# A change to a kernel

A Trainium2 kernel in raw Bass. Each change is traced through the code before it is run; then its result is given, and at the end why.

## The inputs

From the reference program:

~~~python
D_MODEL = 2048
BATCH = 1
SEQ = 256
DEPTH = 1
CHUNK = 64
N_META = 16
LEAD_PAD = CHUNK - N_META
Q_BLOCK = 128
MIX_WIDTH = D_MODEL
RET_WIDTH = MIX_WIDTH // 2
MLA_WIDTH = MIX_WIDTH - RET_WIDTH
RET_HEADS = 8
RET_HEAD_DIM = RET_WIDTH // RET_HEADS
MLA_HEADS = 8
MLA_V_DIM = MLA_WIDTH // MLA_HEADS
MLA_NOPE_DIM = 128
MLA_ROPE_DIM = 64
Q_LORA = 512
KV_LORA = 256
MLA_QK_DIM = MLA_NOPE_DIM + MLA_ROPE_DIM
D_FF = 4 * D_MODEL
ROPE_BASE = 10000.0
EPS = 1e-6
IN_SIZES = [RET_WIDTH, RET_WIDTH, RET_WIDTH, RET_WIDTH, Q_LORA, KV_LORA, MLA_ROPE_DIM]
IN_WIDTH = int(sum(IN_SIZES))
IN_SPLITS = [int(v) for v in np.cumsum(IN_SIZES)[:-1]]
kernel_name = "hymba_retention_mla_streaming_block"
_drawn_inputs = setup_inputs
def setup_inputs(seed: int = 0) -> dict:
    key = jax.random.key(seed)
    ks = jax.random.split(key, 16)
    f32 = jnp.float32
    def w(k, shape, fan_in):
        return jax.random.normal(k, shape, f32) * (fan_in ** -0.5)
    def gain(k, shape):
        return 1.0 + 0.02 * jax.random.normal(k, shape, f32)
    return {
        "x": jax.random.normal(ks[0], (BATCH, SEQ, D_MODEL), f32),
        "meta_tokens": jax.random.normal(ks[1], (N_META, D_MODEL), f32),
        "norm_mix_g": gain(ks[2], (DEPTH, D_MODEL)),
        "w_in": w(ks[3], (DEPTH, D_MODEL, IN_WIDTH), D_MODEL),
        "ret_out_g": gain(ks[4], (DEPTH, RET_WIDTH)),
        "q_norm_g": gain(ks[5], (DEPTH, Q_LORA)),
        "w_uq": w(ks[6], (DEPTH, Q_LORA, MLA_HEADS * MLA_QK_DIM), Q_LORA),
        "kv_norm_g": gain(ks[7], (DEPTH, KV_LORA)),
        "w_uk": w(ks[8], (DEPTH, KV_LORA, MLA_HEADS * MLA_NOPE_DIM), KV_LORA),
        "w_uv": w(ks[9], (DEPTH, KV_LORA, MLA_HEADS * MLA_V_DIM), KV_LORA),
        "mla_out_g": gain(ks[10], (DEPTH, MLA_WIDTH)),
        "w_o": w(ks[11], (DEPTH, MIX_WIDTH, D_MODEL), MIX_WIDTH),
        "norm_mlp_g": gain(ks[12], (DEPTH, D_MODEL)),
        "w_up": w(ks[13], (DEPTH, D_MODEL, D_FF), D_MODEL),
        "w_down": w(ks[14], (DEPTH, D_FF, D_MODEL), D_FF),
        "final_norm_g": gain(ks[15], (D_MODEL,)),
    }
def setup_inputs(seed=0):
    import zlib
    import numpy as np
    out = dict(_drawn_inputs(seed))
    spreads = {}
    factors = {'ret_out_g': 8.0,
     'q_norm_g': 4.841,
     'kv_norm_g': 3.386,
     'mla_out_g': 4.997,
     'norm_mlp_g': 3.66,
     'final_norm_g': 2.751}
    for name, (base, spread) in spreads.items():
        noise = np.random.default_rng([zlib.crc32(name.encode()), seed]).standard_normal(out[name].shape)
        drawn = base * np.exp(spread * noise) if base else spread * noise
        out[name] = __import__('jax').numpy.asarray(drawn.astype(out[name].dtype))
    for name, factor in factors.items():
        out[name] = (out[name] * factor).astype(out[name].dtype)
    return out
~~~

## The kernel

This version passes the check below. Parts that the changes do not touch are left out, as marked.

~~~python
from contextlib import ExitStack
import numpy as np
import concourse.bass as bass
from concourse import mybir
F32 = mybir.dt.float32
F32R = mybir.dt.float32r
ALU = mybir.AluOpType
ACT = mybir.ActivationFunctionType
AX = mybir.AxisListType
P = 128
D = 2048
FRAMES = 256
# ... lines 13 to 21 left out
KT = D // P
W = KT * P
# ... lines 24 to 28 left out
CHUNK_OF = {name: c for c, name in enumerate(PLAN)}
BLOCK_OF = {name: b for b, name in enumerate(n for n in PLAN if n[0] not in "VM")}
HALF_OF = {name: w for w, name in enumerate(n for n in PLAN if n[0] in ("cq", "q", "gate"))}
# ... lines 32 to 35 left out
SEGS = 4
SEG = DFF // P // SEGS
TILES = FRAMES // P
GROUP = 512
GROUPS = D // GROUP
PER_CHUNK = W // GROUP
HALF_D = SEG // 2
C_SEG = SEG + 2 * HALF_D
C_END = C_MLP + SEGS * C_SEG
RAWS_MLP = 3
PAIRS = 4
QUADS = 2
PLAIN = QUADS * PER_CHUNK
MIX = [("pair", 0), ("first", 0), ("pair", 1), ("second", 0), ("pair", 2), ("first", 1), ("pair", 3), ("second", 1)]
TAIL_MIX = [("quad", q) for _ in range(2) for q in range(SEG // PER_CHUNK)]
assert HALF_D == len(MIX) == len(TAIL_MIX)
def down_mix(s):
    return MIX + (MIX if s < SEGS - 1 else TAIL_MIX)
MIXES = 2 * SEGS - 1
PAIR_CHUNKS = [C_MLP + s * C_SEG + SEG + d for s in range(SEGS) for d, (kind, _) in enumerate(down_mix(s)) if kind == "pair"]
PAIR_OF = {c: i for i, c in enumerate(PAIR_CHUNKS)}
READ_ORDER = ("p2", "p6", "p1", "p7", "p5", "p4", "p3")
STEPS = 7
WO_ORDER = [*range(HEADS - 1), *range(HEADS, 2 * HEADS), HEADS - 1]
# ... lines 60 to 65 stand in the diff
K_END = 2437
G_MIX, G_Q, G_KV, G_RET, G_MLA, G_MLP, G_FIN = 0, 16, 20, 22, 30, 38, 54
G_END = 70
VALUE_TILES = ((0, P), (P, P), (2 * P, 2 * META))
Q0K, Q1K = META + P, TOK
SCORES = Q0K + Q1K
D_B, D_C, D_END = FRAMES, FRAMES + 192, 512
EVENTS = """hi_ready lo_ready chunk_used acc_read half_b
# ... lines 74 to 81 left out
x_back wo_res ht_ps ht gfin m_hi m_lo h_sq h_ss h_ss_ps h_sd h_rstd
up_r up_sq up_hi up_lo s_sum s_hi s_lo t_31 t_2 t_4 t_hi t_lo t_used p_read p8_read merged
dn_ps dn_h fin_ss fin_g fin_pre fin_sd fin_rstd fin_act fin_dve stored
gains_landed consts_landed table_in
w_0a w_0b w_0c w_1a w_1c part_hi part_lo""".split()
def hymba_block(nc, w_in, w_o, w_up, w_down, x_all, x_frames, gains_in, consts_in, gfin_in, out):
    ctx = ExitStack()
    with ctx:
        sem = {n: ctx.enter_context(nc.semaphore(n)) for n in EVENTS}
# ... lines 91 to 95 left out
        def place(name, shape, dt=F32):
            t = nc.alloc_sbuf_tensor_at(name, [P] + shape, dt, offset=here[0])
            size = 4
            for n in shape:
                size *= n
            here[0] += (size + 31) // 32 * 32
            return t
# ... lines 103 to 123 left out
        res = place("res", [TILES, D])
# ... lines 125 to 176 left out
        assert here[0] <= res_at + TILES * D * 4
# ... lines 178 to 188 left out
        assert here[0] <= res_at + TILES * D * 4
        here[0] = xs_at
        gfin = place("gfin", [D])
# ... lines 192 to 196 left out
        t_raw = place("t_raw", [3 * GROUP])
        kept_at = here[0]
        kept = [place("kept0", [7, GROUP]), place("kept1", [5, GROUP])]
        assert here[0] <= res_at
        here[0] = kept_at + 7 * GROUP * 4
        act_x = place("act_x", [PAIRS, 2 * FRAMES], F32R)
        here[0] = at + RAWS_MLP * W * 4
        t_hi = place("t_hi", [3 * GROUP], F32R)
        kept_p5 = place("kept_p5", [GROUP])
        assert here[0] <= at + RAWS * W * 4
        here[0] = consts_at + K_DIST * 4
        t_lo = place("t_lo", [3 * GROUP], F32R)
        kept_p4 = place("kept_p4", [GROUP])
        assert here[0] <= consts_at + K_EPS * 4
        KEPT = {"p1": 0, "p6": 1, "p2": 2, "p3": 3, "p7": 4, "p5": 5, "p4": 6}
# ... lines 212 to 218 stand in the diff
        here[0] = rv_at
        sq_hi = place("sq_hi", [FRAMES], F32R)
        here[0] = sq_at
        sq_lo = place("sq_lo", [FRAMES], F32R)
        def bank(name):
            return ctx.enter_context(nc.psum_tensor(name, [P, 512], F32))
        acc = [bank(f"acc{i}") for i in range(2)]
        ps_qn, ps_qr, ps_kn, ps_v, ps_x, ps_y = (bank(n) for n in ("ps_qn", "ps_qr", "ps_kn", "ps_v", "ps_x", "ps_y"))
        turned = (ps_qn, ps_qr)
        prod = {"p1": ps_qr, "p2": ps_kn, "p3": ps_v, "p4": acc[1], "p5": ps_x, "p6": ps_qn, "p7": acc[0], "p8": ps_y}
        tail_acc = {2: (ps_kn, ps_qn), 3: (ps_qr, ps_x)}
# ... lines 230 to 240 left out
        v_banks = (ps_qn, ps_qr, ps_kn, ps_v, ps_x, ps_y)
# ... lines 242 to 256 left out
        def halves(t, c, part):
            return t[c % 2][:, part * W // 2:(part + 1) * W // 2]
        def raw_half(c, part):
            return raw[raw_of(c)][:, part * W // 2:(part + 1) * W // 2]
        block = ctx.enter_context(nc.Block())
        @block.sync
        def _(sp):
            def load(src, c, more=0):
                if c >= RAWS:
                    before = c - (RAWS_MLP if c >= C_MLP + RAWS_MLP else RAWS)
                    sp.wait_ge(sem["lo_ready"], 2 * before + 2 + 2 * more)
                    if before in PAIR_OF:
                        sp.wait_ge(sem["t_4"], PAIR_OF[before] + 1)
                sp.dma_start(raw[raw_of(c)][:], src).then_inc(raw_landed[raw_of(c)], 16)
            def piece(c, a, b, landed):
                sp.dma_start(raw[c][:, a * P:b * P], w_in[c, :, a * P:b * P]).then_inc(landed, 16)
            def x_load(n):
                a, b = X_PARTS[n]
                sp.dma_start(x_in[:, a:b, :], x_all[:, a:b, :]).then_inc(x_part[n], 16)
# ... lines 276 to 288 left out
            sp.dma_start(consts[:], consts_in).then_inc(sem["consts_landed"], 16)
            load(w_in[6], 6)
            load(w_in[7], 7)
            with sp.Fori(1, C_WO // 4 - 1) as i:
# ... lines 293 to 296 left out
            sp.wait_ge(sem["mla_o_ps"], HEADS)
            sp.wait_ge(sem["ret_o_ps"], HEADS)
            sp.dma_start(h_res[:], x_frames).then_inc(sem["x_back"], 16)
            with sp.Fori(1, KT // 4) as i:
                for j in range(4):
                    load(w_o[4 * i + j], C_WO + j, 4 * i)
            for s in range(SEGS):
                c0 = C_MLP + s * C_SEG
                for j in range(SEG):
                    load(w_up[SEG * s + j], c0 + j)
                for d in range(2 * HALF_D):
                    load(w_down[2 * HALF_D * s + d], c0 + SEG + d)
                    if s == SEGS - 1 and d == HALF_D:
                        sp.wait_ge(sem["chunk_used"], 2 * (c0 + SEG))
                        sp.dma_start(gfin[:], gfin_in).then_inc(sem["gfin"], 16)
# ... lines 312 to 319 stand in the diff
        @block.tensor
        def _(pe):
            def mm(o, l, m, start=True, stop=True):
                return pe.matmul(o, l, m, start=start, stop=stop)
            def wide(c, b, wide_of, hi_of, more=0, bmore=0, first=True, last=True, span=(0, KT), ready=None, late=False):
                a = acc[b % 2]
                for n in range(*span):
                    k = n
                    if n % 8 == 0:
                        pe.wait_ge(sem["lo_ready"], 2 * c + n // 8 + 1 + 2 * more)
                    if n == 0 and first and b >= 2:
# ... lines 331 to 333 left out
                    wh = hi[c % 2][:, k * P:k * P + P]
                    wl = lo[c % 2][:, k * P:k * P + P]
                    end = last and n == KT - 1
                    if end:
                        mm(a[:, FRAMES:], wl, hi_of(k), False, False)
                    m = mm(a[:].rearrange("p (a t) -> p a t", a=2), wh, wide_of(k), first and n == 0, end)
                    if not end:
                        m = mm(a[:, FRAMES:], wl, hi_of(k), False, False)
                    if n % 8 == 7 and not (late and n == 7):
                        m.then_inc(sem["chunk_used"], 2 if late else 1)
# ... lines 344 to 349 left out
            def narrow_step(c, k, b):
                a = acc[b % 2][:, 0:TOK]
                wh = hi[c % 2][:, k * P:k * P + P]
                wl = lo[c % 2][:, k * P:k * P + P]
                mm(a, wl, xs[:, k, 0:TOK], k == 0, False)
                mm(a, wh, xs[:, k, TOK:], False, False)
                return mm(a, wh, xs[:, k, 0:TOK], False, k == KT - 1)
            def narrow(name, ready=None):
                c, b = CHUNK_OF[name], BLOCK_OF[name]
                for k in range(KT):
# ... lines 360 to 366 left out
                    if k % 8 == 7:
                        m.then_inc(sem["chunk_used"], 1)
            def first_pair():
                for n, (c, k0, k1) in enumerate(PIECES):
# ... lines 371 to 375 left out
                    if c == 0 and k1 == 8:
                        m.then_inc(sem["chunk_used"], 1)
                for c in range(2):
                    pe.wait_ge(sem["lo_ready"], 2 * c + 2)
                    for k in range(8, KT):
# ... lines 381 to 383 left out
                        if c == 1 and k == 8:
                            m.then_inc(sem["chunk_used"], 1)
                    m.then_inc(sem["chunk_used"], 1)
            def frames(name, ready=None):
                wide(CHUNK_OF[name], BLOCK_OF[name], x_wide, x_hi, ready=ready)
            def latent(o, c, col, m_hi, m_lo, first, last):
                wh, wl = hi[c % 2][:, col:col + P], lo[c % 2][:, col:col + P]
                mm(o, wl, m_hi, first, False)
                mm(o, wh, m_lo, False, False)
                return mm(o, wh, m_hi, False, last)
            def mla_queries_keys(p):
# ... lines 395 to 403 left out
                m.then_inc(sem["chunk_used"], 1)
# ... lines 405 to 411 left out
                for j in range(2):
# ... lines 413 to 415 left out
                    m.then_inc(*((sem["kn_ps"], 1) if j == 0 else (sem["chunk_used"], 1)))
            def mla_all_values():
# ... lines 418 to 421 left out
                for g in range(2):
                    for t0, tn in VALUE_TILES:
                        if n == 2:
                            pe.wait_ge(sem["kv_lo"], 1 + KVL // P)
                        if n == 3:
                            pe.wait_ge(sem["kv_var"], 1)
                            pe.wait_ge(sem["cq_sum"], QL // P)
                            for t in range(TILES):
                                m = mm(cq_col[:, t:t + 1], cq_ss[:, t * P:t * P + P], ones[:, 0:1])
# ... lines 431 to 433 left out
                        for k in range(KVL // P):
# ... lines 435 to 439 left out
                            col = slice(k * 2 * GROUP + g * GROUP, k * 2 * GROUP + (g + 1) * GROUP)
                            mm(o, s_hi, hi[c % 2][:, col], k == 0, False)
                            mm(o, s_hi, lo[c % 2][:, col], False, False)
                            m = mm(o, s_lo, hi[c % 2][:, col], False, k == KVL // P - 1)
                            if n == 5 and k == 0:
                                m.then_inc(sem["chunk_used"], 1)
                        n += 1
                        m.then_inc(*((sem["v_ps"], 1) if n < 6 else (sem["chunk_used"], 1)))
            def mla_scores(h):
# ... lines 449 to 454 left out
                for n, (c0, keys) in enumerate(((0, Q0K), (Q0K, Q1K))):
# ... lines 456 to 458 left out
                    mm(o, qn[:, 1, q], kn[:, j, 0, 0:keys], True, False)
                    mm(o, qn[:, 0, q], kn[:, j, 1, 0:keys], False, False)
                    mm(o, qrs[:, j, r_], krs[:, j, 1, 0:keys], False, False)
                    mm(o, qn[:, 0, q], kn[:, j, 0, 0:keys], False, False)
                    m = mm(o, qrs[:, j, r_], krs[:, j, 0, 0:keys], False, True)
                m.then_inc(sem["mla_s_ps"], 1)
            def mla_turn(h):
                pe.wait_ge(sem["mla_p"], 4 * h + 4)
                for n, c0 in enumerate((0, Q0K)):
# ... lines 468 to 470 left out
            def mla_values(h):
# ... lines 472 to 476 left out
                mm(ps_qn[:, 0:FRAMES], v_all[:, 0, col], pt_f[:, 0:FRAMES], True, False)
                mm(ps_qn[:, P:FRAMES], v_all[:, 1, col], pt_f[:, FRAMES:], False, False)
                late = ps_qn[:, 0:FRAMES].rearrange("p (n t) -> p n t", n=2)[:, :, CHUNK:]
                mm(late, v_all[0:2 * META, 2, col], pt_m[0:2 * META, :].rearrange("p (n t) -> p n t", n=2), False,
                   True).then_inc(sem["mla_o_ps"], 1)
            def ret_scores(g):
# ... lines 483 to 489 left out
                mm(ps_x[:, 0:D_B], rk[:, 0:P], rq[:])
                mm(ps_x[:, D_B:D_C], rk[:, P:2 * P], rq[:, CHUNK:])
                mm(ps_x[0:META, D_C:], rk[:, 2 * P:], rq[:, 3 * CHUNK:]).then_inc(sem["ret_s_ps"], 1)
                pe.transpose(ps_y[:, 0:P], rv[:, 0:P], ident)
                pe.transpose(ps_y[:, P:2 * P], rv[:, P:2 * P], ident)
                pe.transpose(ps_y[0:META, 2 * P:3 * P], rv[:, 2 * P:], ident).then_inc(sem["ret_y_ps"], 1)
            def ret_values(g):
# ... lines 497 to 501 left out
                mm(ps_qr[:, 0:FRAMES], ret_v[:, 0:P], ret_s[:, 0:D_B], True, False)
                mm(ps_qr[:, CHUNK:FRAMES], ret_v[:, P:2 * P], ret_s[:, D_B:D_C], False, False)
                mm(ps_qr[:, 3 * CHUNK:FRAMES], ret_v[0:META, 2 * P:], ret_s[0:META, D_C:], False,
                   True).then_inc(sem["ret_o_ps"], 1)
            def ret_var(g):
# ... lines 507 to 509 left out
                mm(ps_y[:, 0:FRAMES], ones_r[:], sq_lo[:], True, False)
                mm(ps_y[:, 0:FRAMES], ones_r[:], sq_hi[:], False, True).then_inc(sem["var_ps"], 1)
# ... lines 512 to 516 left out
            mm(ps_x[:, 0:TOK], ones, x_sq[:, 0, :]).then_inc(sem["ss_x_ps"], 1)
            for n in range(TILES):
                mm(ps_y[:, n:n + 1], x_sq[:, 0, META + n * P:META + n * P + P], ones[:, 0:1])
            pe.wait_ge(sem["kv_sum"], 1)
            mm(ps_v[:, 0:TOK], ones, kv_sq[:, 0, :]).then_inc(sem["ss_k_ps"], 1)
# ... lines 522 to 526 left out
            def mla_total():
                pe.wait_ge(sem["mla_ss"], HEADS)
                mm(ps_kn[:, 0:FRAMES], ones, sum_sq[:]).then_inc(sem["mla_ss_ps"], 1)
# ... lines 530 to 573 left out
            def turn(j):
                pe.wait_ge(sem["acc_read"], B_WO + j + 1)
                if j % 4 == 0 and j:
                    pe.wait_ge(sem["ht"], TILES * (j // 4))
                for t in range(TILES):
# ... lines 579 to 585 left out
            def act_of(s, n, t):
                if n < PLAIN:
                    tile = act_p[:, n, :]
                elif s == SEGS - 1 and n % 2 == 0:
                    tile = act_x[:, (n - PLAIN) // 2, :]
                elif n % 2:
                    tile = act_p[:, PLAIN + (n - PLAIN) // 2, :]
                else:
                    assert t == 0
                    i = (n - PLAIN) // 2
# ... lines 596 to 604 stand in the diff
                mix, first, last = 2 * s + g, i == 0, i == PAIRS - 1
                p, a, b = PAIR_OF[c], PLAIN + 2 * i, PLAIN + 2 * i + 1
                def mixed_act(n):
                    return act_w[:, i, 0, (1 + n) * P:(2 + n) * P], act_w[:, i, 1, (1 + n) * P:(2 + n) * P]
                def mixed_weight(n):
                    return t_hi[:, n * GROUP:(n + 1) * GROUP], t_lo[:, n * GROUP:(n + 1) * GROUP]
                pe.wait_ge(sem["lo_ready"], 2 * c + 1)
                pe.wait_ge(sem["up_lo"], SEG * s + b + 1)
# ... lines 613 to 643 stand in the diff
            for s in range(SEGS):
                c0, b0 = C_MLP + s * C_SEG, B_MLP + s * SEG
                def m_parts(k):
                    pe.wait_ge(sem["m_lo"], k + 1)
                if s:
                    pe.wait_ge(sem["p_read"], STEPS * 2 * s - 1)
                for j in range(SEG):
                    wide(c0 + j, b0 + j, x_wide, x_hi, ready=m_parts if s == 0 and j == 0 else None)
                    if s == 0 and j == 0:
                        turn(KT - 1)
                        pe.wait_ge(sem["h_ss"], KT)
                        mm(ps_x[:, 0:FRAMES], ones, sum_sq[:]).then_inc(sem["h_ss_ps"], 1)
                cd = c0 + SEG
                if s == 0:
                    pe.wait_ge(sem["ht"], TILES * KT // 4)
                    pe.wait_ge(sem["h_sd"], 1)
                mixes = down_mix(s)
                for d in range(2 * HALF_D if s < SEGS - 1 else HALF_D):
# ... lines 662 to 665 left out
                    elif kind == "first":
                        quad_chunk(s, c, n, (prod["p2"], prod["p4"]), (False, False), (False, False))
                    else:
                        if n == 0 and 2 * s + g:
                            pe.wait_ge(sem["p8_read"], 2 * s + g)
                        quad_chunk(s, c, n, (prod["p3"], prod["p8"]), (False, n == 0), (n == QUADS - 1, n == QUADS - 1))
            cd = C_END - HALF_D
            quads = SEG // PER_CHUNK
            pe.wait_ge(sem["up_lo"], SEGS * SEG)
            for n, g in enumerate((2, 3)):
# ... lines 676 to 689 stand in the diff
            def copy(o, i):
                return act.activation(o, i, ACT.Copy)
            def split_hi(c, part, more=0):
                if c >= C_END:
                    return
                if part == 0:
                    act.wait_ge(raw_landed[raw_of(c)], 16 * landings(c) + 4 * more)
                act.wait_ge(sem["chunk_used"], 2 * (c - 2) + part + 1 + 2 * more)
                if c in PAIR_OF and part == 1:
                    act.wait_ge(sem["t_2"], PAIR_OF[c] + 1)
                copy(halves(hi, c, part), raw_half(c, part)).then_inc(sem["hi_ready"], 1)
                if c in PAIR_OF and part == 1:
                    act.wait_ge(sem["t_4"], PAIR_OF[c] + 1)
                    act.wait_ge(sem["t_used"], PAIR_OF[c])
                    copy(t_hi[:], t_raw[:]).then_inc(sem["t_hi"], 1)
            def b_copy(c, w, more=0):
                act.wait_ge(sem["chunk_used"], 2 * c + 2 + 2 * more)
# ... lines 707 to 727 left out
            def x_square(n):
                act.activation(x_sq[:, 4 * n:4 * n + 4, :], x_in[:, 4 * n:4 * n + 4, :],
                               ACT.Square).then_inc(sem["ssx"], 1)
# ... lines 731 to 752 left out
            act.activation(kv_sq[:], ckv[:], ACT.Square).then_inc(sem["kv_sq"], 1)
            def wide_of(name):
                wide_block(CHUNK_OF[name], BLOCK_OF[name], HALF_OF[name])
            def cq_round(k):
                act.wait_ge(sem["acc_read"], BLOCK_OF["cq", k] + 1)
                act.activation(cq_sq[:, k, :], cq[:, k, :], ACT.Square).then_inc(sem["cq_sq"], 1)
# ... lines 759 to 764 left out
            act.activation(rx_sd[:], ps_x[:, 0:TOK], ACT.Sqrt, bias=eps, scale=1.0 / D).then_inc(sem["rx_sd"], 1)
            wide_of(("cq", 2))
            act.wait_ge(sem["kv_var"], 1)
            act.activation(kv_f[:], kv_var[:], ACT.Sqrt, bias=eps, scale=1.0 / KVL).then_inc(sem["kv_sd"], 1)
# ... lines 769 to 775 left out
            def crossed(name, plain, swapped_):
                c, a = CHUNK_OF[name], acc[BLOCK_OF[name] % 2]
                split_hi(c + 2, 0)
                act.wait_ge(sem["chunk_used"], 2 * c + 2)
# ... lines 780 to 788 left out
            act.activation(fq[:], fq_x[:], ACT.Sqrt, scale=float(NOPE + ROPE)).then_inc(sem["fq_sd"], 1)
            def v_read(n):
# ... lines 791 to 793 left out
                copy(v_all[0:tn, tile, g * GROUP:(g + 1) * GROUP], v_banks[n][0:tn, :]).then_inc(sem["v_ready"], 1)
# ... lines 795 to 798 left out
            def mla_round_in(p):
# ... lines 800 to 809 left out
                act.wait_ge(sem["chunk_used"], 2 * c + 2)
# ... lines 811 to 824 left out
            def mla_exp(h):
                for n, (c0, keys) in enumerate(((0, Q0K), (Q0K, Q1K))):
                    act.wait_ge(sem["mla_max"], 2 * h + n + 1)
                    act.activation(probs[:, c0:c0 + keys], probs[:, c0:c0 + keys], ACT.Exp, bias=stats[:, n:n + 1],
                                   accum_out=stats[:, 2 + n:3 + n]).then_inc(sem["mla_exp"], 1)
# ... lines 830 to 834 left out
            def mla_square(h):
                act.wait_ge(sem["mla_o"], h + 1)
                act.activation(t2[:], mla_o[:, h, :], ACT.Square).then_inc(sem["mla_sq"], 1)
# ... lines 838 to 841 left out
            def ret_out(g):
# ... lines 843 to 846 left out
                act.activation(sq[:], ps_qr[:, 0:FRAMES], ACT.Square).then_inc(sem["ret_sq"], 1)
                act.activation(sq_hi[:], ps_qr[:, 0:FRAMES], ACT.Square).then_inc(sem["ret_sq_hi"], 1)
            def ret_root(g):
                act.wait_ge(sem["var_ps"], g + 1)
                act.activation(z[:], ps_y[:, 0:FRAMES], ACT.Sqrt, bias=eps, scale=1.0 / HD).then_inc(sem["ret_sd"], 1)
# ... lines 852 to 857 left out
            for h in range(HEADS):
# ... lines 859 to 880 left out
                if early:
# ... lines 882 to 884 left out
                    act.activation(rstd[:], ps_kn[:, 0:FRAMES], ACT.Sqrt, bias=eps,
# ... lines 886 to 914 left out
            def wo_block(j, j0, more=0):
                wide_block(C_WO + j0, B_WO + j0, W_WO + j0, more)
                act.wait_ge(sem["acc_read"], B_WO + j0 + 1 + more)
                act.activation(sq[:], h_res[:, j, :], ACT.Square).then_inc(sem["h_sq"], 1)
                act.activation(xs[:, j, META:TOK], h_res[:, j, :], ACT.Identity,
                               scale=gain(G_MLP + j)).then_inc(sem["m_hi"], 1)
            def turned_read(n):
                act.wait_ge(sem["ht_ps"], n + 1)
                for t in range(TILES):
                    copy(res[:, t, n * GROUP:(n + 1) * GROUP], turned[t][:]).then_inc(sem["ht"], 1)
            for j in range(KT):
                wo_block(j, j)
                if j % 4 == 0 and j:
                    turned_read(j // 4 - 1)
            def sums_hi(n):
                act.wait_ge(sem["s_sum"], 4 * n + 4)
                copy(act_w[:, n % PAIRS, 0, P:], sums[:].rearrange("p n t -> p (n t)")).then_inc(sem["s_hi"], 1)
            def read_out(s, g, names):
                for name in names:
                    copy(kept_of(g, name), prod[name][:]).then_inc(sem["p_read"], 1)
# ... lines 935 to 942 stand in the diff
                               accum_out=fin_ss[:, t, g:g + 1]).then_inc(sem["fin_ss"], 1)
            for s in range(SEGS):
                c0, b0, w0 = C_MLP + s * C_SEG, B_MLP + s * SEG, W_MLP + s * SEG
                for j in range(SEG):
                    n = SEG * s + j
                    pair = (j - PLAIN) // 2
                    acc_of[0] = acc[(b0 + j) % 2]
# ... lines 950 to 954 left out
                    if s == 0 and j == 0:
                        act.wait_ge(sem["h_ss_ps"], 1)
                        act.activation(rstd[:], ps_x[:, 0:FRAMES], ACT.Sqrt, bias=eps, scale=1.0 / D).then_inc(sem["h_sd"], 1)
                    act.wait_ge(sem["up_r"], n + 1)
                    if j < PLAIN or j % 2:
                        slot = j if j < PLAIN else PLAIN + pair
                        act.activation(sq[:], r[:], ACT.Square).then_inc(sem["up_sq"], 1)
                        act.activation(act_p[:, slot, 0:FRAMES], r[:], ACT.Square).then_inc(sem["up_hi"], 1)
                    elif s == SEGS - 1:
                        if pair == 0:
                            act.wait_ge(sem["merged"], 2 * STEPS * s)
                        act.activation(t2[:], r[:], ACT.Square).then_inc(sem["up_sq"], 1)
                        act.activation(act_x[:, pair, 0:FRAMES], r[:], ACT.Square).then_inc(sem["up_hi"], 1)
                    else:
                        act.activation(t2[:], r[:], ACT.Square).then_inc(sem["up_sq"], 1)
                        act.activation(act_w[:, pair, 0, 0:P], r[:, 0:P], ACT.Square).then_inc(sem["up_hi"], 1)
                    if s == 0 and j == 0:
                        turned_read(GROUPS - 1)
                cd = c0 + SEG
                for d, (kind, n) in enumerate(down_mix(s)):
# ... lines 975 to 978 left out
                    if kind == "second" and n == QUADS - 1:
                        act.wait_ge(sem["chunk_used"], 2 * c + 2)
                        read_out(s, g, READ_ORDER[6:])
                    split_hi(c + 2, 1)
                    if kind == "pair" and n == PAIRS - 1:
                        if s:
                            act.wait_ge(sem["merged"], 2 * STEPS * s)
                        act.wait_ge(sem["chunk_used"], 2 * c + 2)
                        read_out(s, g, READ_ORDER[:3])
                        act.wait_ge(sem["t_used"], PAIR_OF[c] + 1)
                        read_out(s, g, READ_ORDER[3:6])
                    if kind == "quad" and d == HALF_D + 3:
                        act.wait_ge(sem["merged"], STEPS * MIXES)
                        for t in range(TILES):
                            square(0, t)
                    if kind == "quad" and d == HALF_D + 4:
                        for t in range(TILES):
                            square(1, t)
# ... lines 997 to 1011 stand in the diff
                return dve.tensor_tensor(o, a, b, op)
            def split_lo(c, part, more=0):
                if c >= C_END:
                    return
                p = PAIR_OF.get(c)
                if p is not None:
                    u = raw[raw_of(c)][:].rearrange("p (j f) -> p j f", j=PER_CHUNK)
                    t_of = t_raw[:].rearrange("p (j f) -> p j f", j=3)
                if p is not None and part == 0:
# ... lines 1021 to 1028 left out
                dve.wait_ge(sem["hi_ready"], 2 * c + part + 1 + 2 * more)
                tt(halves(lo, c, part), raw_half(c, part), halves(hi, c, part).bitcast(F32),
                   ALU.subtract).then_inc(sem["lo_ready"], 1)
                if p is not None and part == 1:
                    dve.wait_ge(sem["t_hi"], p + 1)
                    tt(t_lo[:], t_raw[:], t_hi[:].bitcast(F32), ALU.subtract).then_inc(sem["t_lo"], 1)
            def sum_ab(o, b, w, wmore=0):
                dve.wait_ge(sem["half_b"], w + 1 + wmore)
                return tt(o, acc[b % 2][:, 0:FRAMES], half_b[w % 2][:], ALU.add)
# ... lines 1038 to 1042 left out
            def piece_lo(c, a, b, done, count):
                dve.wait_ge(sem[done], count)
# ... lines 1045 to 1049 left out
            def x_sum(n, step):
                dve.wait_ge(sem["ssx"], step)
                tt(x_sq[:, 0:n, :], x_sq[:, 0:n, :], x_sq[:, n:2 * n, :], ALU.add).then_inc(sem["ssx"], 1)
            def kv_read(c):
                dve.wait_ge(sem["chunk_used"], 2 * c + 2)
# ... lines 1055 to 1079 left out
            tt(kv_sq[:, 0, :], kv_sq[:, 0, :], kv_sq[:, 1, :], ALU.add).then_inc(sem["kv_sum"], 1)
# ... lines 1081 to 1084 left out
            def cq_rest(k):
# ... lines 1086 to 1088 left out
                else:
                    dve.wait_ge(sem["cq_sum"], k)
                    tt(cq_ss[:], cq_ss[:], cq_sq[:, k, :], ALU.add).then_inc(sem["cq_sum"], 1)
# ... lines 1092 to 1106 left out
            dve.tensor_scalar(fq_x[:], ps_y[:, 0:2], EPS / D, EPS * EPS, ALU.mult, ALU.add).then_inc(sem["fq_x"], 1)
# ... lines 1108 to 1136 left out
            tt(kr_t[:], kr_t[:], kr_s[:], ALU.add).then_inc(sem["kr_raw"], 1)
# ... lines 1138 to 1146 left out
            dve.scalar_tensor_tensor(out=fq_x[:], in0=cq_col[:, 0:TILES], scalar=1.0 / QL, in1=fq_x[:], op0=ALU.mult,
                                     op1=ALU.add).then_inc(sem["fq_v"], 1)
# ... lines 1149 to 1151 left out
            for j in range(2):
                tt(krs[:, j, 1, :], kr_z[:, j, :], krs[:, 1 - j, 0, :].bitcast(F32), ALU.add).then_inc(sem["kr_lo"], 1)
            dve.wait_ge(sem["fq_sd"], 1)
            dve.reciprocal(fq[:], fq[:]).then_inc(sem["fq"], 1)
            def v_read(n):
# ... lines 1157 to 1160 left out
                else:
                    dve.wait_ge(sem["chunk_used"], 2 * CHUNK_OF["V", 0] + 2)
                dve.tensor_copy(v_all[0:tn, tile, g * GROUP:(g + 1) * GROUP],
# ... lines 1164 to 1168 left out
            def mla_rest_in(p):
# ... lines 1170 to 1177 left out
                tt(qr_u[:], qr_u[:], qr_s[:], ALU.add).then_inc(sem["qr_z"], 1)
# ... lines 1179 to 1194 left out
            def q_rope(h):
# ... lines 1196 to 1199 left out
                tt(rq[:], rq[:], swq[:], ALU.add).then_inc(sem["rq_ready"], 1)
            def k_rope(h):
# ... lines 1202 to 1208 left out
                tt(rk[:], rk[:], swk[:], ALU.add).then_inc(sem["rk_ready"], 1)
            def v_norm(h):
                c, b = CHUNK_OF["v", h], BLOCK_OF["v", h]
                split_lo(c + 2, 0)
                dve.wait_ge(sem["chunk_used"], 2 * c + 2)
                tt(rv[:], acc[b % 2][:, 0:TOK], rstdx[:], ALU.mult).then_inc(sem["acc_read"], 1)
                split_lo(c + 2, 1)
            def mla_softmax(h):
# ... lines 1217 to 1219 left out
                for n, (c0, keys) in enumerate(((0, Q0K), (Q0K, Q1K))):
                    dve.scalar_tensor_tensor(out=probs[:, c0:c0 + keys], in0=ps_qn[:, c0:c0 + keys], scalar=fq[:, n:n + 1],
                                             in1=mask[:, c0:c0 + keys], op0=ALU.mult, op1=ALU.add).then_inc(sem["mla_s"], 1)
                for n, (c0, keys) in enumerate(((0, Q0K), (Q0K, Q1K))):
# ... lines 1224 to 1226 left out
            def mla_norm(h):
# ... lines 1228 to 1230 left out
                for n, (c0, keys) in enumerate(((0, P), (Q0K, 2 * P))):
# ... lines 1232 to 1243 left out
            def ret_in(g):
# ... lines 1245 to 1253 left out
                frames_v = ps_y[:, 0:2 * P].rearrange("p (n d) -> p n d", n=2)
                dve.tensor_reduce(mu[:, 0:2], frames_v, AX.X, ALU.add).then_inc(sem["ret_mu"], 1)
                dve.tensor_reduce(mu[0:META, 2:3], ps_y[0:META, 2 * P:3 * P], AX.X, ALU.add).then_inc(sem["ret_mu"], 1)
                dve.wait_ge(sem["ret_mu"], 2 * g + 1)
                dve.scalar_tensor_tensor(out=ret_v[:, 0:2 * P].rearrange("p (n d) -> p n d", n=2),
                                         in0=mu[:, 0:2].unsqueeze(2).broadcast_to([P, 2, P]), scalar=-1.0 / HD,
                                         in1=frames_v, op0=ALU.mult, op1=ALU.add).then_inc(sem["ret_v"], 1)
                dve.wait_ge(sem["ret_mu"], 2 * g + 2)
                dve.scalar_tensor_tensor(out=ret_v[0:META, 2 * P:], in0=mu[0:META, 2:3].broadcast_to([META, P]),
                                         scalar=-1.0 / HD, in1=ps_y[0:META, 2 * P:3 * P], op0=ALU.mult,
                                         op1=ALU.add).then_inc(sem["ret_v"], 1)
# ... lines 1265 to 1268 left out
            def ret_den(g):
                dve.wait_ge(sem["gate_exp"], g + 1)
                dve.wait_ge(sem["ret_sd"], g + 1)
                dve.scalar_tensor_tensor(out=gate[:], in0=gate[:], scalar=1.0, in1=z[:], op0=ALU.add,
# ... lines 1273 to 1334 left out
            dve.wait_ge(sem["chunk_used"], 2 * c + 2)
# ... lines 1336 to 1357 left out
            def residual(n, b, res_ready):
                dve.wait_ge(res_ready[0], res_ready[1])
                tt(h_res[:, n, :], acc[b % 2][:, 0:FRAMES], t2[:], ALU.add).then_inc(sem["acc_read"], 1)
# ... lines 1361 to 1375 left out
            def mixed_acts(n):
                a0, a1, b0_, b1 = t2[:, 0:P], t2[:, P:], sq[:, 0:P], sq[:, P:]
                tt(sums[:, 0, :], a1, b1, ALU.add).then_inc(sem["s_sum"], 1)
# ... lines 1379 to 1383 left out
            def merge(n):
                mix, step = (n // STEPS, n % STEPS) if n < STEPS * (MIXES - 1) else (MIXES - 1, n % STEPS)
                g = 0 if mix == MIXES - 1 else 1 - mix % 2
                f = g * 2 * GROUP
                k = kept[g]
                top = res[:, 0, f:f + 2 * GROUP].rearrange("p (j f) -> p j f", j=2)
                low = res[:, 1, f:f + 2 * GROUP].rearrange("p (j f) -> p j f", j=2)
                right = res[:, :, f + GROUP:f + 2 * GROUP]
                def both(name):
                    return kept_of(g, name).unsqueeze(1).broadcast_to([P, 2, GROUP])
                if step == 0:
                    dve.wait_ge(sem["p_read"], STEPS * min(mix // 2 * 2 + 2, MIXES))
                    dve.wait_ge(sem["p8_read"], min(mix // 2 * 2 + 2, MIXES))
                    m = tt(k[:, 1, :], k[:, 1, :], k[:, 0, :], ALU.add)
                elif step == 1:
                    m = tt(top, top, k[:, 2:4, :], ALU.add)
                else:
                    dve.wait_ge(sem["merged"], STEPS * mix + (0, 0, 1, 2, 0, 4, 6)[step])
                    if step == 2:
                        m = tt(k[:, 4, :], k[:, 4, :], k[:, 1, :], ALU.add)
                    elif step == 3:
                        m = tt(top, top, k[:, 0:2, :], ALU.add)
                    elif step == 4:
                        m = tt(low[:, 0, :], low[:, 0, :], kept_of(g, "p4"), ALU.add)
                    elif step == 5:
                        m = tt(right, right, both("p5"), ALU.add)
                    else:
                        m = tt(low, low, both("p7"), ALU.add)
                m.then_inc(sem["merged"], 1)
            def group_add(g, t):
                part = res[:, t, g * GROUP:(g + 1) * GROUP]
                tt(part, tail_acc[g][t][:], part, ALU.add).then_inc(sem["dn_h"], 1)
            def group_gain(g):
                dve.wait_ge(sem["gfin"], 16)
                dve.wait_ge(sem["fin_ss"], TILES * (g + 1))
                for t in range(TILES):
                    part = res[:, t, g * GROUP:(g + 1) * GROUP]
                    tt(part, part, gfin[:, g * GROUP:(g + 1) * GROUP], ALU.mult).then_inc(sem["fin_g"], 1)
            merges = 0
            for s in range(SEGS):
                c0, b0, w0 = C_MLP + s * C_SEG, B_MLP + s * SEG, W_MLP + s * SEG
                for j in range(SEG):
# ... lines 1426 to 1443 left out
                    elif s == SEGS - 1:
# ... lines 1445 to 1456 left out
                if s == 0:
                    dve.wait_ge(sem["ht"], TILES * KT // 4)
                for d, (kind, n) in enumerate(down_mix(s)):
# ... lines 1460 to 1464 left out
                    if kind == "second" and n == QUADS - 1:
                        dve.wait_ge(sem["chunk_used"], 2 * c + 2)
                        f = g * 2 * GROUP + GROUP
                        tt(res[:, 1, f:f + GROUP], prod["p8"][:], res[:, 1, f:f + GROUP], ALU.add).then_inc(sem["p8_read"], 1)
                    if kind == "quad":
# ... lines 1470 to 1473 left out
                        if q == 3:
                            dve.wait_ge(sem["chunk_used"], 2 * c + 2)
                            for t in range(TILES):
                                group_add(2, t)
                        if 4 <= q <= 6:
                            group_gain(q - 4)
            assert merges == STEPS * MIXES
            for t in range(TILES):
                dve.tensor_reduce(fin_pre[:, t:t + 1], fin_ss[:, t, 0:GROUPS - 1], AX.X, ALU.add).then_inc(sem["fin_pre"], 1)
# ... lines 1483 to 1500 stand in the diff
                return pool.tensor_tensor(o, a, b, op)
            pool.memset(sum_sq[:], 0.0).then_inc(sem["meta_pad"], 1)
            def q_cos(h):
                pool.wait_ge(sem["acc_read"], BLOCK_OF["q", h] + 1)
                tt(rq[:], zq[:], cos_r[:, META:], ALU.mult).then_inc(sem["rq_cos"], 1)
            def k_cos(h):
                pool.wait_ge(sem["acc_read"], BLOCK_OF["k", h] + 1)
                tt(rk[:], zk[:], cos_r, ALU.mult).then_inc(sem["rk_cos"], 1)
            def mla_sum(h):
                pool.wait_ge(sem["mla_sq"], h + 1)
                tt(sum_sq[:], sum_sq[:], t2[:], ALU.add).then_inc(sem["mla_ss"], 1)
# ... lines 1512 to 1530 left out
            def res_sum(n, w, wm, done):
                pool.wait_ge(sem["half_b"], w + 1 + wm)
                tt(t2[:], half_b[w % 2][:], h_res[:, n, :], ALU.add).then_inc(done, 1)
# ... lines 1534 to 1537 left out
            with pool.Fori(0, KT // 4) as i:
                for j in range(4):
                    res_sum(4 * i + j, W_WO + j, 4 * i, sem["wo_res"])
                    pool.wait_ge(sem["h_sq"], 4 * i + j + 1)
                    tt(sum_sq[:], sum_sq[:], sq[:], ALU.add).then_inc(sem["h_ss"], 1)
# ... lines 1543 to 1587 left out
def kernel(x, meta_tokens, norm_mix_g, w_in, ret_out_g, q_norm_g, w_uq, kv_norm_g, w_uk, w_uv, mla_out_g, w_o,
# ... lines 1589 to 1607 left out
    down = a(w_down)[0].reshape(SEGS, SEG, P, GROUPS, GROUP)
    def down_chunk(s, g, kind, n):
        pair = PLAIN + 2 * n
        tiles = {"pair": [(pair + 1, 2 * g), (pair + 1, 2 * g + 1), (pair, 2 * g + 1), (pair, 2 * g)],
                 "first": [(PER_CHUNK * n + j, 2 * g) for j in range(PER_CHUNK)],
                 "second": [(PER_CHUNK * n + j, 2 * g + 1) for j in range(PER_CHUNK)]}
        return np.concatenate([down[s, k, :, f, :] for k, f in tiles[kind]], 1)
    def last_chunk(d, q):
        return np.concatenate([down[SEGS - 1, PER_CHUNK * q + j, :, 2 + d // (SEG // PER_CHUNK), :] for j in range(PER_CHUNK)], 1)
    down = np.stack([last_chunk(d - HALF_D, n) if kind == "quad" else down_chunk(s, d // HALF_D, kind, n)
                     for s in range(SEGS) for d, (kind, n) in enumerate(down_mix(s))])
# ... lines 1619 to 1623 left out
    out_proj = blocks(a(w_o)[0].reshape(KT, P, D)[WO_ORDER].reshape(D, D))
    ins = {"w_in": stream_in, "w_o": out_proj, "w_up": up, "w_down": down,
           "x_all": tokens, "x_frames": frames, "gains_in": gains, "consts_in": constants(),
           "gfin_in": np.broadcast_to(a(final_norm_g)[None], (P, D))}
# ... lines 1628 to 1630 left out
    aps["out"] = nc.dram_tensor("out", (P, TILES, D), F32, kind="ExternalOutput").ap()
    hymba_block(nc, **aps)
    got = run(nc, [ins], core_ids=[0]).results[0]["out"]
    return got.transpose(1, 0, 2).reshape(1, FRAMES, D)
~~~

## The check

Each version is built for the chip and then run in the instruction-level simulator with its race detector on. The run must end, and the outputs must be finite and agree with the reference within bounds. A version can fail by a data race, a semaphore race, a deadlock, NaN or inf, wrong values, a read of memory that it has not written, or a refusal by the build. The simulator fills memory that was never written with NaN and refuses most reads of bytes that still belong to an earlier tile.

## Change 1, to the kernel above

~~~diff
--- before.py
+++ after.py
@@ -60,6 +60,7 @@
 PIECES = ((0, 0, 2), (0, 2, 4), (1, 0, 4), (0, 4, 8), (1, 4, 8))
 X_PARTS = ((0, 2), (2, 4), (4, 8), (8, 12), (12, 16))
 ACT_SCALED = 1024
+LAST_PARTS = ((0, 0, 512), (1, 0, 256), (1, 256, 512))
 M_R, M_K = 2 * QL, 3 * QL
 K_ID, K_CEN, K_ONE, K_DIST, K_MASK, K_LG, K_COSR, K_SINR, K_COSM, K_SINM, K_EPS, K_SEL, K_TAIL = (
     0, 128, 256, 384, 896, 1312, 1320, 1592, 1864, 2136, 2432, 2433, 2435)
@@ -212,7 +213,7 @@
         here[0] = half_at
         fin_sq = place("fin_sq", [GROUP])
         here[0] = rstdx_at
-        fin_ss = place("fin_ss", [TILES, GROUPS])
+        fin_ss = place("fin_ss", [TILES, GROUPS + 1])
         fin_pre = place("fin_pre", [TILES])
         fin_sd = place("fin_sd", [TILES])
         fin_rstd = place("fin_rstd", [TILES])
@@ -312,8 +313,6 @@
             sp.wait_ge(sem["fin_act"], 1)
             sp.wait_ge(sem["fin_dve"], 2)
             sp.dma_start(out[:, 0, :], res[:, 0, :]).then_inc(sem["stored"], 16)
-            sp.wait_ge(sem["fin_act"], 2)
-            sp.dma_start(out[:, 1, 0:ACT_SCALED], res[:, 1, 0:ACT_SCALED]).then_inc(sem["stored"], 16)
             sp.wait_ge(sem["fin_dve"], 4)
             sp.dma_start(out[:, 1, ACT_SCALED:], res[:, 1, ACT_SCALED:]).then_inc(sem["stored"], 16)
             sp.wait_ge(sem["stored"], 48)
@@ -596,9 +595,9 @@
                     return act_w[:, i, 0, 0:P], act_w[:, i, 1, 0:P]
                 return tile[:, t * P:t * P + P], tile[:, FRAMES + t * P:FRAMES + t * P + P]
             def product(o, x, w, first, last):
-                mm(o[:], x[0], w[0], first, False)
-                mm(o[:], x[0], w[1], False, False)
-                return mm(o[:], x[1], w[0], False, last)
+                mm(o, x[0], w[0], first, False)
+                mm(o, x[0], w[1], False, False)
+                return mm(o, x[1], w[0], False, last)
             def unit(c, j):
                 return hi[c % 2][:, j * GROUP:(j + 1) * GROUP], lo[c % 2][:, j * GROUP:(j + 1) * GROUP]
             def pair_chunk(s, g, i, c):
@@ -613,31 +612,31 @@
                 pe.wait_ge(sem["s_lo"], PAIRS * s + i + 1)
                 if first and mix:
                     pe.wait_ge(sem["p_read"], STEPS * (mix - 1) + 1)
-                m = product(prod["p2"], act_of(s, b, 0), unit(c, 0), first, last)
+                m = product(prod["p2"][:], act_of(s, b, 0), unit(c, 0), first, last)
                 if not first:
-                    m = product(prod["p3"], mixed_act(3), unit(c, 1), False, False).then_inc(sem["chunk_used"], 1)
+                    m = product(prod["p3"][:], mixed_act(3), unit(c, 1), False, False).then_inc(sem["chunk_used"], 1)
                 pe.wait_ge(sem["lo_ready"], 2 * c + 2)
                 if first and mix:
                     pe.wait_ge(sem["p_read"], STEPS * (mix - 1) + 3)
-                product(prod["p6"], mixed_act(1), unit(c, 2), first, last)
-                m = product(prod["p1"], act_of(s, a, 0), unit(c, 3), first, last)
+                product(prod["p6"][:], mixed_act(1), unit(c, 2), first, last)
+                m = product(prod["p1"][:], act_of(s, a, 0), unit(c, 3), first, last)
                 if first:
                     if mix:
                         pe.wait_ge(sem["p_read"], STEPS * mix)
-                    m = product(prod["p3"], mixed_act(3), unit(c, 1), True, False)
+                    m = product(prod["p3"][:], mixed_act(3), unit(c, 1), True, False)
                 m.then_inc(sem["chunk_used"], 2 if first else 1)
                 pe.wait_ge(sem["t_lo"], p + 1)
                 if first and g == 0:
                     pe.wait_ge(sem["acc_read"], B_MLP + SEG * (s + 1))
-                product(prod["p7"], mixed_act(2), mixed_weight(0), first, last)
-                product(prod["p5"], mixed_act(0), mixed_weight(1), first, last)
-                product(prod["p4"], act_of(s, b, 1), mixed_weight(2), first, last).then_inc(sem["t_used"], 1)
+                product(prod["p7"][:], mixed_act(2), mixed_weight(0), first, last)
+                product(prod["p5"][:], mixed_act(0), mixed_weight(1), first, last)
+                product(prod["p4"][:], act_of(s, b, 1), mixed_weight(2), first, last).then_inc(sem["t_used"], 1)
             def quad_chunk(s, c, q, banks, firsts, lasts):
                 for j in range(PER_CHUNK):
                     if j % 2 == 0:
                         pe.wait_ge(sem["lo_ready"], 2 * c + j // 2 + 1)
                     for t in range(TILES):
-                        m = product(banks[t], act_of(s, PER_CHUNK * q + j, t), unit(c, j), firsts[t] and j == 0,
+                        m = product(banks[t][:], act_of(s, PER_CHUNK * q + j, t), unit(c, j), firsts[t] and j == 0,
                                     lasts[t] and j == PER_CHUNK - 1)
                     if j % 2 == 1:
                         m.then_inc(sem["chunk_used"], 1)
@@ -676,14 +675,15 @@
                 pe.wait_ge(sem["p_read"], STEPS * (MIXES - 1) + (2, 6)[n])
                 for q in range(quads - 2 * n):
                     quad_chunk(SEGS - 1, cd + quads * n + q, q, tail_acc[g], (q == 0, q == 0), (q == quads - 1, q == quads - 1))
-            for t in range(TILES):
+            for t, a, b in LAST_PARTS:
                 for q in range(quads - 2, quads):
                     c = cd + quads + q
                     for j in range(PER_CHUNK):
                         if j % 2 == 0:
                             pe.wait_ge(sem["lo_ready"], 2 * c + j // 2 + 1)
-                        m = product(tail_acc[3][t], act_of(SEGS - 1, PER_CHUNK * q + j, t), unit(c, j), False,
-                                    q == quads - 1 and j == PER_CHUNK - 1)
+                        wh, wl = unit(c, j)
+                        m = product(tail_acc[3][t][:, a:b], act_of(SEGS - 1, PER_CHUNK * q + j, t), (wh[:, a:b], wl[:, a:b]),
+                                    False, b == GROUP and q == quads - 1 and j == PER_CHUNK - 1)
                 m.then_inc(sem["dn_ps"], 1)
         @block.scalar
         def _(act):
@@ -935,8 +935,6 @@
             def square(g, t):
                 if g == 2:
                     act.wait_ge(sem["dn_h"], t + 1)
-                elif g == 3:
-                    act.wait_ge(sem["dn_h"], TILES + t + 1)
                 if g or t:
                     act.wait_ge(sem["fin_ss"], TILES * g + t)
                 act.activation(fin_sq[:], res[:, t, g * GROUP:(g + 1) * GROUP], ACT.Square,
@@ -997,15 +995,25 @@
                     if kind == "quad" and d == HALF_D + 5:
                         for t in range(TILES):
                             square(2, t)
-            for t in range(TILES):
-                square(GROUPS - 1, t)
-                act.wait_ge(sem["fin_ss"], TILES * (GROUPS - 1) + t + 1)
-                act.wait_ge(sem["fin_pre"], 3)
-                act.activation(fin_sd[:, t:t + 1], fin_ss[:, t, GROUPS - 1:], ACT.Sqrt, bias=fin_pre[:, t:t + 1],
+            done = TILES * (GROUPS - 1)
+            for n, (t, a, b) in enumerate(LAST_PARTS):
+                f = (GROUPS - 1) * GROUP
+                act.wait_ge(sem["dn_h"], TILES + n + 1)
+                act.wait_ge(sem["fin_ss"], done + n)
+                act.activation(fin_sq[:, a:b], res[:, t, f + a:f + b], ACT.Square,
+                               accum_out=fin_ss[:, t, GROUPS - 1 + a // (GROUP // 2):GROUPS + a // (GROUP // 2)]).then_inc(sem["fin_ss"], 1)
+                if b < GROUP:
+                    continue
+                act.wait_ge(sem["fin_ss"], done + n + 1)
+                act.wait_ge(sem["fin_pre"], (3, 4)[t])
+                last = GROUPS - 1 + a // (GROUP // 2)
+                act.activation(fin_sd[:, t:t + 1], fin_ss[:, t, last:last + 1], ACT.Sqrt, bias=fin_pre[:, t:t + 1],
                                scale=1.0 / D).then_inc(sem["fin_sd"], 1)
                 act.wait_ge(sem["fin_rstd"], t + 1)
                 act.activation(res[:, t, 0:ACT_SCALED], res[:, t, 0:ACT_SCALED], ACT.Identity,
                                scale=fin_rstd[:, t:t + 1]).then_inc(sem["fin_act"], 1)
+            act.wait_ge(sem["fin_act"], TILES)
+            act.dma_start(out[:, 1, 0:ACT_SCALED], res[:, 1, 0:ACT_SCALED]).then_inc(sem["stored"], 16)
         @block.vector
         def _(dve):
             def tt(o, a, b, op):
@@ -1483,18 +1491,25 @@
             dve.wait_ge(sem["fin_pre"], 2)
             dve.tensor_scalar(fin_pre[:], fin_pre[:], 1.0 / D, EPS, ALU.mult, ALU.add).then_inc(sem["fin_pre"], 1)
             dve.wait_ge(sem["fin_g"], TILES * (GROUPS - 1))
-            for t in range(TILES):
-                dve.wait_ge(sem["dn_ps"], t + 1)
-                group_add(GROUPS - 1, t)
+            for n, (t, a, b) in enumerate(LAST_PARTS):
+                part = res[:, t, GROUP * (GROUPS - 1) + a:GROUP * (GROUPS - 1) + b]
+                dve.wait_ge(sem["dn_ps"], n + 1)
+                tt(part, tail_acc[GROUPS - 1][t][:, a:b], part, ALU.add).then_inc(sem["dn_h"], 1)
+                if b < GROUP:
+                    dve.wait_ge(sem["fin_ss"], TILES * (GROUPS - 1) + n + 1)
+                    dve.wait_ge(sem["fin_pre"], 3)
+                    dve.scalar_tensor_tensor(out=fin_pre[:, t:t + 1], in0=fin_ss[:, t, GROUPS - 1:GROUPS], scalar=1.0 / D,
+                                             in1=fin_pre[:, t:t + 1], op0=ALU.mult, op1=ALU.add).then_inc(sem["fin_pre"], 1)
+                    continue
                 dve.wait_ge(sem["fin_sd"], t + 1)
                 dve.reciprocal(fin_rstd[:, t:t + 1], fin_sd[:, t:t + 1]).then_inc(sem["fin_rstd"], 1)
                 dve.wait_ge(sem["fin_rstd"], t + 1)
-                a, b = ACT_SCALED, GROUP * (GROUPS - 1)
-                dve.tensor_scalar(res[:, t, a:b], res[:, t, a:b], fin_rstd[:, t:t + 1], None,
+                c, d = ACT_SCALED, GROUP * (GROUPS - 1)
+                dve.tensor_scalar(res[:, t, c:d], res[:, t, c:d], fin_rstd[:, t:t + 1], None,
                                   ALU.mult).then_inc(sem["fin_dve"], 1)
-                dve.wait_ge(sem["dn_h"], TILES + t + 1)
-                dve.scalar_tensor_tensor(out=res[:, t, b:], in0=res[:, t, b:], scalar=fin_rstd[:, t:t + 1],
-                                         in1=gfin[:, b:], op0=ALU.mult, op1=ALU.mult).then_inc(sem["fin_dve"], 1)
+                dve.wait_ge(sem["dn_h"], TILES + n + 1)
+                dve.scalar_tensor_tensor(out=res[:, t, d:], in0=res[:, t, d:], scalar=fin_rstd[:, t:t + 1],
+                                         in1=gfin[:, d:], op0=ALU.mult, op1=ALU.mult).then_inc(sem["fin_dve"], 1)
         @block.gpsimd
         def _(pool):
             def tt(o, a, b, op):
~~~

### Trace

1. The diff, hunk by hunk.
   - `LAST_PARTS` is a new tuple of three (tile, column range) parts.
   - `fin_ss` grows from [2,4] to [2,5] floats.
   - SP loses its wait on `fin_act` 2 and the store of `out[:, 1, 0:1024]`.
   - `product` takes an AP instead of a tensor, and its callers pass `[:]`.
   - The last PE loop runs over three parts of `tail_acc[3]` and raises `dn_ps` three times.
   - `square` loses its g == 3 branch.
   - The ACT tail squares by part, scales, then issues the removed store itself.
   - The DVE tail adds by part, folds `fin_ss` column 3 into `fin_pre` for tile 1, and renames a, b to c, d.

2. `fin_ss` storage. `place` rounds to 32 bytes: 2\*4\*4 = 32 becomes 40, rounded to 64. The three small tensors behind it move by 32 bytes each, inside the region begun at `rstdx_at`. That name's own extent is in a left-out line, but the growth is 32 bytes and `rstdx` covers `TOK` tokens (Q0K = META + P and TOK bound it well above 160 bytes). Column 4 is new: tile 1 writes it with a = 256, from `GROUPS - 1 + 1` = 4 to 5. Tile 0 column 4 is never written. Is it read? Tile 0 has `last = 3`, and `fin_pre` reduces only `0:GROUPS - 1`, columns 0 to 2. No read touches it.

3. `product` callers. Every visible call gives `prod[..][:]` or `banks[t][:]`, the same [128,512] operand as before. The tail call gives `tail_acc[3][t][:, a:b]`, with weights `(wh[:, a:b], wl[:, a:b])`: shapes 512, 256, 256 on both sides. Legal for the PE, output inside one bank.

4. Accumulation bits. `tail_acc[3]` is `(ps_qr, ps_x)`. The earlier loop with n = 1 starts each bank with `(q == 0, q == 0)` over all 512 columns, so the bits are set for every column. The part matmuls all have start False and add to that partial sum. Part 1 leaves `stop` False because b = 256; part 2 ends with True. The Trainium skill's PSUM page says `last_mm` has no observable effect on hardware and that hardware allows a synchronised mid-group read, so on the chip the missing stop does not spoil the values.

5. Semaphore counts.
   - `dn_ps`: PE reaches 1, 2, 3; DVE waits n + 1 = 1, 2, 3.
   - `dn_h`: group 2 gives 2; parts give 3, 4, 5. ACT waits 3, 4, 5. DVE's scaling waits `TILES + n + 1`: 3 for tile 0, 5 for tile 1.
   - `fin_ss`: six squares give 6, so `done` = 6; parts wait 6, 7, 8 and raise to 7, 8, 9. DVE at n = 1 waits 8. ACT at n = 0 waits 7, at n = 2 waits 9.
   - `fin_pre`: two reductions give 2, the affine gives 3, the fold gives 4. ACT waits 3 for tile 0 and 4 for tile 1.
   - `stored`: SP posts 16 twice and ACT 16 once, with one wait at the full total 48.
   All are met, and each full total names its increments.

6. Can the order across engines cycle? DVE at n = 0 waits `fin_sd` 1, from ACT after `dn_h` 3, which DVE raised before. ACT then waits `fin_rstd` 1, raised by DVE's reciprocal, before it reaches n = 1. DVE at n = 1 adds, raises `dn_h` 4 and waits `fin_ss` 8; ACT has only `fin_rstd` ahead of that, already raised. At n = 2 the same chain repeats with 5, 9, `fin_sd` 2. PE waits only on `lo_ready`. No cycle.

7. Values. Tile 1: `fin_pre[1]` = sum0..2/D + EPS, plus column 3 /D; ACT adds column 4 /D by its `scale` and `bias`. That is the full mean of squares. DVE's final product covers `d` = 1536 to 2048, both halves of the tile, after both squares were taken, because `fin_sd` 2 follows them. The arithmetic agrees with the old one.

8. The moved store. ACT reads `res[:, 1, 0:1024]` after `fin_act` 2, raised by its own second scaling. SP's remaining stores keep their waits, `fin_act` 1 with `fin_dve` 2 for tile 0, and `fin_dve` 4 for tile 1's upper half. ACT is an HWDGE issuer, so the operand is legal. Closed by `act.wait_ge(sem["fin_act"], TILES)`.

9. PSUM access during the split. Parts 1 and 2 both use `tail_acc[3][1]`, which is `ps_x`, a [128,512] F32 tensor: 2048 bytes per partition, exactly one bank. PE's sequence for tile 1 is: 2 quads × 4 units × 3 = 24 matmuls into `ps_x[:, 0:256]`, the last raising `dn_ps` to 2; then at once 24 matmuls into `ps_x[:, 256:512]`, raising it to 3. Is there any PE wait between the two parts? Only `lo_ready` on chunks `cd + quads + q`, and part 0 already waited for those same values. So nothing holds PE.

10. DVE's side: after `dn_ps` 2 it runs `tt(part, tail_acc[GROUPS - 1][t][:, a:b], part, ALU.add)`, reading `ps_x[:, 0:256]` on all 128 partitions. Nothing orders this read against PE's second 24 writes into columns 256 to 511. The bytes are disjoint, so there is no byte race; is the bank shared? Yes: same bank, all four quadrants. The PSUM page states that PE writing while VectorE reads one bank × quadrant raises `PSUM_COLLISION`, disjoint columns included, and that the hardware does not arbitrate.

11. Could timing keep them apart? DVE first does tile 0's add, waits for ACT's square and root, then does two scalings of 512 columns, while PE runs part 1. PE's part 2 follows part 1 directly, and the DVE read falls either inside it or after it, by speed alone. No semaphore decides. The old loop gave tile 0 `ps_qr` and tile 1 `ps_x`, each read only after its own bank's last matmul; that separation is what the column split removes. Part 0's read of `ps_qr` beside PE's writes to `ps_x` stays on different banks.

12. Weighing. Counts, values, storage and liveness close. The open place found is DVE reading `ps_x[:, 0:256]` after `dn_ps` 2 while PE writes `ps_x[:, 256:512]`, unordered in one bank on every schedule. The forecast is a PSUM bank conflict reported as a data race; the remaining doubt is whether the detector goes by bank or by bytes.

Verdict before the run: it fails with a data race (chance of passing: 10 in 100).

### Result

The version failed with a data race.

~~~text
PsumBankConflict: PSUM bank conflict (core 0): DVE READ(ps_x) and the earlier PE WRITE(ps_x) both use PSUM bank 6, partitions 0-31, and nothing orders them: the earlier instruction is PE instruction #6064 and engine DVE is only synchronized with PE instructions through #6056.
Prior Instruction I-7509 :  PE Matmult out=[dt.float32@ps_x_set+256:[[512, 128], [1, 256]]] in=[dt.float32r@lo0_55_set+1280:[[2048, 128], [1, 256]], dt.float32r@act_x_126_set+640:[[2048, 128], [1, 128]]] start_tensor_calc=False stop_tensor_calc=False tile_size=(128, 128) tile_position=(0, 0) 
Current Instruction I-11998 : DVE TensorTensor wait:S[dn_ps]>=2 out=[dt.float32@res_68_set+3584:[[4096, 128], [1, 256]]] in=[dt.float32@ps_x_set:[[512, 128], [1, 256]], dt.float32@res_68_set+3584:[[4096, 128], [1, 256]]] op=AluOpType.add  update:S[dn_h]++1
~~~

## Trying a fix

Steps 9 and 10 found this fault. PE #6064, the +256 write into ps_x, belongs to part 2; I-11998 is the DVE add after dn_ps 2, synchronized only through #6056. The repair moves part 2's products to acc[0], free since p_read 48.

~~~diff
--- before.py
+++ after.py
@@ -683,6 +683,7 @@
                             pe.wait_ge(sem["lo_ready"], 2 * c + j // 2 + 1)
                         wh, wl = unit(c, j)
-                        m = product(tail_acc[3][t][:, a:b], act_of(SEGS - 1, PER_CHUNK * q + j, t), (wh[:, a:b], wl[:, a:b]),
-                                    False, b == GROUP and q == quads - 1 and j == PER_CHUNK - 1)
+                        o = acc[0][:, 0:b - a] if a else tail_acc[3][t][:, a:b]
+                        m = product(o, act_of(SEGS - 1, PER_CHUNK * q + j, t), (wh[:, a:b], wl[:, a:b]),
+                                    a > 0 and q == quads - 2 and j == 0, q == quads - 1 and j == PER_CHUNK - 1)
                 m.then_inc(sem["dn_ps"], 1)
         @block.scalar
@@ -1493,7 +1494,8 @@
             dve.wait_ge(sem["fin_g"], TILES * (GROUPS - 1))
             for n, (t, a, b) in enumerate(LAST_PARTS):
-                part = res[:, t, GROUP * (GROUPS - 1) + a:GROUP * (GROUPS - 1) + b]
+                part = res[:, t, GROUP * (GROUPS - 1) + a:]
+                summed = acc[0][:, 0:b - a] if a else tail_acc[GROUPS - 1][t][:]
                 dve.wait_ge(sem["dn_ps"], n + 1)
-                tt(part, tail_acc[GROUPS - 1][t][:, a:b], part, ALU.add).then_inc(sem["dn_h"], 1)
+                tt(part, summed, part, ALU.add).then_inc(sem["dn_h"], 1)
                 if b < GROUP:
                     dve.wait_ge(sem["fin_ss"], TILES * (GROUPS - 1) + n + 1)
~~~

After dn_ps 2 the DVE adds all of ps_x, whose upper columns hold quads 0 and 1, while PE fills acc[0] with quads 2 and 3 from a fresh start. After dn_ps 3 DVE adds acc[0]. The two adds to the upper columns are ordered through dn_h 4 and fin_ss 8; no count changes. The remaining risk is an unprinted use of acc[0] or a later hidden fault; both look small. Chance of passing: 87 in 100.

The patched version passed the check.

The run confirms that the bank conflict is gone and that no other fault shows in the simulator; the patched version was not run on a chip. The patch cures the fault and keeps the overlap. It gives up a simple add: DVE handles tile 1's upper 256 columns twice. On "free since p_read 48": `p7` leaves `acc[0]` at 46, and 48 is what PE waits for. That no left-out line uses `acc[0]` in the tail rests on the pass.

## Why change 1 failed

The deciding rule is the Trainium skill's PSUM page: two engines conflict by bank × quadrant, disjoint columns included. Before the change `dn_ps` was raised only after the last matmul into the bank that DVE was about to read, so the semaphore covered the whole bank. A chip would be harmed when the accesses overlap: the page gives status 1004 and wrong reads. Not run on a chip.

The trace in hindsight. Steps 9 and 10 decided it. The result settles step 12's doubt: the detector goes by bank and partition group, since the two column ranges do not meet. The counts of steps 5 and 9 hold when recomputed, and the patched version leaves them as they are. Step 2's room behind `rstdx_at` rests on left-out lines; the patched version keeps that layout and passed.

To carry over. When a PSUM accumulation is split by columns so that one part can be read early, check whether TensorE still writes the other columns of that bank and quadrant: disjoint columns do not separate the engines; another bank, another quadrant or a wait does.
